# A change to a kernel

A Trainium2 kernel in raw Bass. Each change is traced through the code before it is run; then its result is given, and at the end why.

## The inputs

From the reference program:

~~~python
D_MODEL = 2048
BATCH = 1
SEQ = 256
DEPTH = 1
HEAD_DIM = 128
D_MIX = D_MODEL
GLA_HEADS = D_MIX // 2 // HEAD_DIM
GLA_DK = HEAD_DIM // 2
GLA_DV = HEAD_DIM
GLA_RANK = 16
GLA_TAU = 16.0
GLA_CHUNK = 64
FOX_HEADS = D_MIX // 4 // HEAD_DIM
FOX_BLOCK = 128
MEM_HEADS = 4
MEM_TOKENS = 256
N_OUT_HEADS = GLA_HEADS + FOX_HEADS + MEM_HEADS
D_FF = 4 * D_MODEL
EPS = 1e-6
N_MEM = 256
NSA_HEADS = 16
NSA_GROUPS = 4
NSA_HPG = NSA_HEADS // NSA_GROUPS
HEAD_DIM_2 = 64
NSA_WIDTH = NSA_HEADS * HEAD_DIM_2
KV_WIDTH = NSA_GROUPS * HEAD_DIM_2
CMP_LEN = 32
CMP_STRIDE = 16
CMP_HID = 2 * HEAD_DIM_2
SEL_BLK = 64
SEL_TOPN = 16
WIN = 512
Q_BLK = 128
FORCE_SCORE = 1e4
POOL_WINDOWS = (2, 4, 8, 16)
POOL_GROUPS = 4
POOL_WIDTH = D_MODEL // 2
POOL_GW = POOL_WIDTH // POOL_GROUPS
REL_BUCKETS = 32
REL_MAX_DIST = 2048
X_HEADS = 4
X_HEAD_DIM = 128
X_WIDTH = X_HEADS * X_HEAD_DIM
D_FF_2 = -(-8 * D_MODEL // (3 * 256)) * 256
_drawn_inputs = setup_inputs
def setup_inputs(seed=0):
    out = dict(first_inputs(seed))
    for name, value in second_inputs(seed + 1).items():
        if name != "x":
            out[name + "_2"] = value
    return out
def setup_inputs(seed=0):
    import zlib
    import numpy as np
    out = dict(_drawn_inputs(seed))
    spreads = {}
    factors = {'fox_q_norm_g': 8.0,
     'fox_k_norm_g': 8.0,
     'mem_norm_g': 6.809,
     'mem_q_norm_g': 8.0,
     'mem_k_norm_g': 8.0,
     'out_norm_g': 4.692,
     'mlp_norm_g': 2.924,
     'ln_ffn_post_2': 12.813,
     'cmp_pe_2': 16.68,
     'rel_bias_2': 7.553,
     'ln_mix_pre_2': 8.0,
     'ln_mix_post_2': 8.0,
     'ln_x_pre_2': 8.0,
     'ln_x_post_2': 8.0,
     'ln_mem_2': 8.0,
     'ln_ffn_pre_2': 3.119,
     'pool_scale_2': 8.0}
    for name, (base, spread) in spreads.items():
        noise = np.random.default_rng([zlib.crc32(name.encode()), seed]).standard_normal(out[name].shape)
        drawn = base * np.exp(spread * noise) if base else spread * noise
        out[name] = __import__('jax').numpy.asarray(drawn.astype(out[name].dtype))
    for name, factor in factors.items():
        out[name] = (out[name] * factor).astype(out[name].dtype)
    return out
~~~

## The kernel

This version passes the check below. Parts that the changes do not touch are left out, as marked.

~~~python
from contextlib import ExitStack
import numpy as np
import concourse.bass as bass
from concourse import mybir
F32 = mybir.dt.float32
F32R = mybir.dt.float32r
U32 = mybir.dt.uint32
BF16 = mybir.dt.bfloat16
ACT = mybir.ActivationFunctionType
ALU = mybir.AluOpType
AX = mybir.AxisListType.X
P = 128
# ... lines 13 to 15 left out
KB = D // P
NT = 512
CK = 4
SLOTS = 4
EPS = 1e-6
NEG = -1e30
GLA_H, GLA_DK, GLA_RANK, GLA_TAU = 8, 64, 16, 16.0
HD = 128
# ... lines 24 to 51 left out
def shape_constants():
    j, i = np.arange(P)[:, None], np.arange(P)[None, :]
    ident = (j == i).astype(np.float32)
    masks = [((j // (2 * w) == i // (2 * w)) & (j % (2 * w) < w) & (i % (2 * w) >= w)).astype(np.float32)
             for w in LEVELS] + [ident]
# ... lines 57 to 65 left out
    base = np.concatenate([ident, blocks, parts, *masks, causal, sel], 1)
# ... lines 67 to 76 left out
    return base, np.ascontiguousarray(bands), np.where(y > S - 1, REL_BUCKETS, bucket[y])
C_ID, C_BLK = 0, P
C_PART = C_BLK + 8
C_MASK = C_PART + 8
C_CAUSAL = C_MASK + 8 * P
C_SEL = C_CAUSAL + SB * S
C_ALL = C_SEL + 4 * (S + P) // 2
def hybrid_blocks_kernel(nc, a, c_base, c_bands, out):
    es = ExitStack()
    with es:
# ... lines 87 to 96 left out
        def sem(name):
            return es.enter_context(nc.semaphore(name))
        raw = sb("raw", [P, SLOTS, CK, NT])
        whi = sb("whi", [P, 4, 2, NT], F32R)
        wlo = sb("wlo", [P, 4, 2, NT], F32R)
# ... lines 102 to 110 left out
        base = sb("base", [P, C_ALL])
        mkv = sb("mkv", [P, SB, 1024])
        gains = sb("gains", [P, P + 16])
        gain_t, gain2_t = gains[:, 0:P], gains[:, P:P + 16]
# ... lines 115 to 119 left out
        mem_t = sb("mem_t", [P, KB, S], at=spots["mix"])
# ... lines 121 to 150 left out
        second = sb("second", [P, 8, HD], at=spots["xkv"] + 4096)
# ... lines 152 to 173 left out
        gw2 = sb("gw2", [GLA_RANK, 512], at=spots["stage_t"])
# ... lines 175 to 182 left out
        bias = sb("bias", [P, NSA_H, S], at=base_at + 4 * C_MASK)
# ... lines 184 to 206 left out
        assert base_at + 4 * C_MASK + 16384 <= spots["gains"]
        ident = base[:, C_ID:C_ID + P]
        blkmask = base[:, C_BLK:C_BLK + 8]
# ... lines 210 to 215 left out
            return v.rearrange("p (s n) -> p n s", s=2)
        def columns(n, cols=NT):
            return bank(n)[:, 0:cols].rearrange("p (n s) -> p s n", s=2)
        def streams(v):
            return v.rearrange("p (s n) -> p s n", s=2)
        gates = proj2[:, :, NGL:NU]
        w_loaded = [sem(f"w_loaded{i}") for i in range(SLOTS)]
# ... lines 223 to 232 stand in the diff
        n_sq, n_var, n_std, n_rstd = sem("norm_sq"), sem("norm_var"), sem("norm_std"), sem("norm_rstd")
        t_ps, t_y, t_hi, t_lo = sem("t_ps"), sem("t_y"), sem("t_hi"), sem("t_lo")
        dve_order, act_order = sem("dve_order"), sem("act_order")
        post_sq, post_var, post_std, post_done = sem("post_sq"), sem("post_var"), sem("post_std"), sem("post_done")
        a_tps, a_tsb = sem("att_tps"), sem("att_tsb")
        a_log, a_max, a_exp, a_pps, a_psb, a_o = (
            sem(n) for n in ("att_logits", "att_max", "att_exp", "att_pps", "att_psb", "att_o"))
        gla = {n: sem("gla_" + n) for n in ("turned", "gates", "logs", "d", "e", "q", "k", "zero",
# ... lines 241 to 243 left out
        hn = {n: sem("headnorm_" + n) for n in ("sq", "var", "std", "rstd", "rows")}
        hd = {n: sem("heads_" + n) for n in ("rows", "rowed", "logits", "max", "exp", "turned", "pt", "out", "copied", "sq", "rstd",
                                             "over", "mixed")}
        o_ps, o_hi, o_lo = sem("o_turned"), sem("o_hi"), sem("o_lo")
        u_row_done, u_tps, u_hi, u_lo, d_add = sem("u_row"), sem("u_tps"), sem("u_hi"), sem("u_lo"), sem("down_added")
        last_half, last_add = sem("last_half"), sem("last_added")
        ns = {n: sem("nsa_" + n) for n in ("dup", "tk", "xpe", "zero", "t2", "t2s", "hid", "gelu", "hidt", "hidr", "kv", "kvs", "t1", "t1s",
                                           "log", "sub", "exp", "gate", "p", "pps", "psb", "oc", "cmp", "yps", "ysb", "pool",
                                           "pooled")}
        nb = {n: sem("branch_" + n) for n in ("logits", "max", "exp", "scaled", "pt", "pt_act", "pt_dve", "pv", "y", "hi", "lo")}
        merge_gate, y1_done = sem("merge_gate"), sem("y1_done")
        xa = {n: sem("xattn_" + n) for n in ("scaled", "values", "hi", "lo")}
        silu_done = sem("silu_done")
        stored = sem("stored")
# ... lines 258 to 260 left out
        for name, tiles, chunks in (("memkv", 2, 4), ("in1", 2, 4), ("in1b", T1 - 1, 4), ("wout", 4, 4),
# ... lines 262 to 281 left out
        block = es.enter_context(nc.Block())
        w1 = {"memkv": a["w_mem_kv"], "xk": a["w_xkv_2"][0][:, 0:512], "xv": a["w_xkv_2"][0][:, 512:1024], "in1": a["w_in"], "wout": a["w_out"],
              "in2": a["w_in_2"][0], "mixo": a["w_mix_out_2"][0], "xq": a["w_xq_2"][0], "xo": a["w_xo_2"][0]}
        @block.sync
        def _(sp):
            def load(c, src, dst=None, i=None, chunks=0):
                more = 0 if i is None else i
                if c >= SLOTS:
                    sp.wait_ge(lo_done, q_after[c - SLOTS] + more * (2 * chunks))
                d = raw[:, c % SLOTS] if dst is None else dst
                sp.dma_start(d, src).then_inc(w_loaded[c % SLOTS], 16)
            def rows(w, r0, n, c0, cols=NT):
                return w[r0:r0 + n, c0:c0 + cols].rearrange("(k p) n -> p k n", p=P)
            def linear(name, first, last, kchunks=4):
                c0 = seg[name][0]
                for t in range(first, last):
                    for k in range(kchunks):
                        load(c0 + t * kchunks + k, rows(w1[name], k * CK * P, CK * P, t * NT))
            def looped(name, pairs):
                c0 = seg[name][0]
                linear(name, 0, 2)
                with sp.Fori(1, pairs) as i:
                    for j in range(8):
                        load(c0 + j, w1[name][(j % 4) * CK * P:(j % 4 + 1) * CK * P,
                                              bass.ds(i * (2 * NT) + (j // 4) * NT, NT)].rearrange("(k p) n -> p k n", p=P),
                             i=i, chunks=8)
            def tail(name, w, cols, n):
                c = seg[name][0]
                load(c, w[:, cols:cols + n].rearrange("(k p) n -> p k n", p=P),
# ... lines 311 to 318 stand in the diff
            sp.dma_start(raw[:, 1, 0:2], rows(w1["memkv"], 4 * P, 2 * P, 0)).then_inc(ld["second"], 16)
            load(1, rows(w1["memkv"], 6 * P, 2 * P, 0), raw[:, 1, 2:4])
            for k in range(2, 4):
                turned_memory(k)
                load(k, rows(w1["memkv"], k * CK * P, CK * P, 0))
            linear("memkv", 1, 2)
            c0 = seg["in1"][0]
            for t in range(2):
                for k in range(4):
                    load(c0 + 4 * t + k, rows(a["w_in"], k * CK * P, CK * P, t * HALF1, HALF1), raw[:, (c0 + k) % SLOTS, :, 0:HALF1])
            c0 = seg["in1b"][0]
            for t in range(T1 - 1):
                for k in range(4):
                    load(c0 + 4 * t + k, rows(a["w_in"], k * CK * P, CK * P, 2 * HALF1 + t * NT))
# ... lines 333 to 345 left out
            with sp.Fori(0, ng - 2) as i:
# ... lines 347 to 351 left out
            sp.wait_ge(pe_half, seg["in2"][1] + 4)
            for kv in range(2):
                sp.dma_start(cw1[kv][:], a["cmp_w1_2"][0, kv].rearrange("(l p) n -> p l n", p=P)).then_inc(cw1_loaded[kv], 16)
            linear("in2", 2, 6)
            sp.wait_ge(ns["hid"], 1)
            sp.dma_start(band[:].rearrange("p b w s -> p (b w s)"), c_bands).then_inc(band_loaded, 16)
            sp.dma_start(wpool[:].rearrange("p g k n -> p (g k) n"),
# ... lines 359 to 362 left out
            for k in range(4):
                load(c0 + k, rows(w1["in2"], k * CK * P, CK * P, (T2 - 1) * NT))
            c0 = seg["br"][0]
            for t in range(4):
                for k in range(2):
                    load(c0 + 4 * t + k, rows(a["w_br_attn_2"][0], k * 512, 512, t * NT))
                for k in range(2):
                    load(c0 + 4 * t + 2 + k, rows(a["w_br_pool_2"][0], k * 512, 512, t * NT))
# ... lines 371 to 386 left out
            with sp.Fori(0, ng - 2) as i:
# ... lines 388 to 391 left out
            for b in range(SB):
                for t in range(4):
                    sp.wait_ge(post_done, 16 + 4 * b + t + 1)
                    sp.dma_start(out[0, b * P:(b + 1) * P, t * NT:(t + 1) * NT], h[:, b, t * NT:(t + 1) * NT]).then_inc(stored, 16)
            sp.wait_ge(stored, 16 * SB * 4)
# ... lines 397 to 430 left out
        norm_loaded = [None] + [sem(f"{n}_loaded") for n in ("x", "mem2")]
# ... lines 432 to 438 left out
        FLAT = ((mem_t, G_MEM, x2hi, x2lo), (x_t, G_ATTN, xhi, xlo), (mem2_t, G_MEM2, x2hi, x2lo))
        def opening(groups, halves, group, half_):
            group(0)
            for j in range(groups):
                if j + 1 < groups:
                    group(j + 1)
                for k in range(2 * j, 2 * j + 2):
                    if k < halves:
# ... lines 447 to 449 left out
        @block.scalar
        def _(act):
            order = [0]
            def link(ins):
                order[0] += 1
                ins.then_inc(act_order, 1)
                act.wait_ge(act_order, order[0])
# ... lines 457 to 470 stand in the diff
                    act.wait_ge(w_loaded[c % SLOTS], 16 * (loads_before(c) + 1) + more * (16 * halves // 8))
                if q >= 4:
                    act.wait_ge(pe_half, q - 3 + more * halves)
                j = q % 2
                if kn_ is None:
                    return copy(whi[:, q % 4, :, 0:cols], raw[:, c % SLOTS, 2 * j:2 * j + 2, 0:cols]).then_inc(hi_done, 1)
                n = kn_ * KB // 2
                return copy(whi[:, q % 4].rearrange("p k n -> p (k n)")[:, 0:n],
                            raw[:, c % SLOTS].rearrange("p k n -> p (k n)")[:, j * n:(j + 1) * n]).then_inc(hi_done, 1)
# ... lines 480 to 517 left out
            def looped(name, pairs):
# ... lines 519 to 521 left out
                with act.Fori(1, pairs) as i:
                    for k in range(16):
                        hi(q0 + k, i=i, halves=16, chunk=c0 + k // 2)
# ... lines 525 to 550 left out
            def hi_group(quads, j, x):
                t0 = QUADS[quads][0]
                for k in range(2 * j, 2 * j + 2):
                    b, kb = quad_dst(quads, k)
                    act.wait_ge(t_y, t0 + k + 1)
                    copy(x[:, kb:kb + 4, b * P:(b + 1) * P],
                         stage_t[:, (t0 + k) % 2].rearrange("p (k n) -> p k n", n=P)).then_inc(t_hi, 1)
            def enter(quads, name, free=None, halves=8, first=None, early=False, ahead_=3):
# ... lines 559 to 564 left out
                def ahead(k):
                    if k + 4 < halves:
                        hi(q0 + k + 4, chunk=c0 + (k + 4) // 2)
                def begin(j):
# ... lines 569 to 573 left out
                    if j == 0 and halves > 2:
                        for k in range(ahead_, 4):
                            hi(q0 + k, chunk=c0 + k // 2)
                if halves > 2:
                    for k in range(ahead_):
                        hi(q0 + k, chunk=c0 + k // 2)
                opening(n // 2, halves, begin, ahead)
# ... lines 581 to 586 left out
            def load_post_gain(name):
                act.dma_start(post_gain[:], a[name][0:1, :].to_broadcast([P, D])).then_inc(ld["gain"], 16)
            def some(name, first, last, cols=NT):
                c0, q0, _ = seg[name]
                for k in range(first, last):
                    hi(q0 + k, chunk=c0 + k // 2, cols=cols)
            def flat_pair(n, j):
                src, g, x, _ = FLAT[n]
                act.wait_ge(first_flat if (n, j) == (0, 0) else flat_loaded[n][j // 2], 64 if n == 2 else 16)
                for kb in range(2 * j, 2 * j + 2):
                    ins = nc.scalar.activation(x[:, kb], src[:, kb], ACT.Copy, scale=gain_t[:, g + kb:g + kb + 1])
# ... lines 598 to 603 stand in the diff
                                     ).then_inc(feature_squared, 1)
# ... lines 605 to 610 stand in the diff
            feature_squares(3)
            some("memkv", 9, 12)
            for j in range(4):
                some("memkv", 12 + j, 13 + j)
                flat_pair(1, j)
                if j == 1:
                    act.wait_ge(n_var, 1)
                    nc.scalar.activation(s_std, s_var, ACT.Sqrt).then_inc(n_std, 1)
# ... lines 619 to 629 left out
            def exps(ps):
                for half_ in range(2):
                    act.wait_ge(a_max, half_ + 1)
                    for y in range(4 * half_, 4 * half_ + 4):
                        ins = nc.scalar.activation(pr[:, y], ps[:, y * S:(y + 1) * S], ACT.Exp, bias=s_neg[:, y:y + 1],
                                                   accum_out=s_sum[:, y:y + 1])
                ins.then_inc(a_exp, 1)
            def probs(ps):
                act.wait_ge(a_pps, 1)
                copy(pt[:, 0:4], ps[:, 0:1024].rearrange("p (x k n) -> p x k n", k=2, n=P)).then_inc(a_psb, 1)
# ... lines 640 to 648 left out
            def head_rows(m, dst, scale):
                act.wait_ge(hd["rows"], m)
                nc.scalar.activation(dst[:].rearrange("p x s -> p (x s)"), ps_b[:, 1024:2048], ACT.Copy, scale=scale).then_inc(hd["rowed"], 1)
            def head_exps(m, to):
                act.wait_ge(hd["max"], m)
                for y in range(4 * ((m - 1) % 2), 4 * ((m - 1) % 2) + 4):
                    keys = P if m <= 2 and y % 2 == 0 else S
                    src = to[:, y, 0:keys] if m <= 2 else head_ps(y)
                    ins = nc.scalar.activation(to[:, y, 0:keys], src, ACT.Exp, bias=s_neg[:, y:y + 1], accum_out=s_sum[:, y:y + 1])
                ins.then_inc(hd["exp"], 1)
            def head_probs(m, to):
                act.wait_ge(hd["turned"], m)
                c = 4 * ((m - 1) % 2)
                copy(to[:, c:c + 4], ps_b[:, 1024:2048].rearrange("p (x k n) -> p x k n", k=2, n=P)).then_inc(hd["pt"], 1)
# ... lines 663 to 716 left out
            def gla_sparse(n):
# ... lines 718 to 747 left out
                if n == 30:
                    nc.scalar.activation(gz[:], gz[:], ACT.Ln, bias=1.0).then_inc(gla["logs"], 1)
                    nc.scalar.activation(fct[:, 1], fct[:, 1], ACT.Ln, bias=1.0).then_inc(gla["logs"], 1)
                if n == 31:
                    act.wait_ge(gla["turned"], QK_TURNED)
                    copy(gkt[:].rearrange("p x s -> p (x s)"), ps_b[:, 1024:2048]).then_inc(gla["tsb"], 1)
# ... lines 754 to 824 left out
            def up_rows(g, i=None):
                more = 0 if i is None else i
                q = q0 + 8 if g == 0 else q0 + 16 + 16 * (g - 1)
                act.wait_ge(pe_half, q + more * 16)
                if g or i is not None:
                    act.wait_ge(u_tps, g + more)
# ... lines 831 to 839 left out
            def up_hi(g, i=None, base_=0, to=None, ps=None):
                more = 0 if i is None else i
                act.wait_ge(u_tps, base_ + g + 1 + more)
# ... lines 843 to 884 left out
            def sparse(n):
# ... lines 886 to 891 left out
                if n == 30:
                    act.wait_ge(ns["t2"], 1)
                    copy(nkt[:].rearrange("p j r s -> p (j r s)"), ps_b[:, 0:1024]).then_inc(ns["t2s"], 1)
# ... lines 895 to 911 left out
                if n == 61:
                    act.wait_ge(ns["oc"], 1)
                    copy(att_o[:, 0:4].rearrange("p x s -> p (x s)"), ps_b[:, 0:1024]).then_inc(ns["cmp"], 1)
                if n == 72:
                    act.wait_ge(ns["yps"], 1)
                    copy(yt[0][:].rearrange("p x s -> p (x s)"), ps_b[:, 0:1024]).then_inc(ns["ysb"], 1)
# ... lines 918 to 927 left out
                if x is not None:
# ... lines 929 to 931 left out
                    copy(probt[0][:], ps_b[:, 0:768]).then_inc(nb["pt_act"], 1)
            def branch_split(g):
# ... lines 934 to 940 left out
                copy(xhi[:, 2 * g:2 * g + 2], src).then_inc(nb["hi"], 1)
# ... lines 942 to 1006 left out
            for k in range(2):
                act.wait_ge(a_o, 1 + k)
                copy(xhi[:, 2 * k:2 * k + 2], bank(4 + k).rearrange("p (k n) -> p k n", n=S)).then_inc(xa["hi"], 1)
# ... lines 1010 to 1028 left out
            def gate_rows(g, i=None):
                more = 0 if i is None else i
                q = q0 + 8 if g == 0 else q0 + 24 + 24 * (g - 1)
                act.wait_ge(pe_half, q + more * 24)
                if g or i is not None:
                    act.wait_ge(u_row_done, gbase + g + more)
# ... lines 1035 to 1047 left out
            with act.Fori(0, ng - 2) as i:
                for k in range(24):
                    hi(q0 + 32 + k, i=i, halves=24, chunk=c0 + 16 + k // 2)
# ... lines 1051 to 1054 left out
            def last_hi(k):
# ... lines 1056 to 1058 left out
                to = whi_last[:, k] if k < 4 else whi[:, q % 4]
                copy(to, raw[:, c % SLOTS, 2 * (k % 2):2 * (k % 2) + 2]).then_inc(hi_done, 1)
# ... lines 1061 to 1077 left out
        @block.gpsimd
        def _(pool):
# ... lines 1080 to 1094 left out
            pool.dma_start(base[:, P:], c_base[:, P:]).then_inc(ld["base"], 16)
            pool.dma_start(pet[:], a["cmp_pe_t"]).then_inc(ld["cmp"], 16)
            pool.dma_start(cw2[:], a["cmp_w2_t"]).then_inc(ld["cmp"], 16)
            pool.dma_start(gw2[:], a["gla_a_w2"]).then_inc(ld["gw2"], 16)
            pool.dma_start(fbias[:], a["fox_f_b3"].rearrange("(r c) -> r c", c=1)).then_inc(ld["gw2"], 16)
            G = nc.gpsimd
            def normed_keys():
# ... lines 1102 to 1105 left out
                ins.then_inc(hn["rows"], 1)
# ... lines 1107 to 1112 left out
            def distance(l):
# ... lines 1114 to 1119 left out
                G.tensor_tensor(ge[:, l % 2].rearrange("p x (m t) -> p (x m) t", t=2 * w), v,
                                v[:, :, w - 1:w].to_broadcast([P, 4 * S // (2 * w), 2 * w]), ALU.subtract).then_inc(gla["d"], 1)
# ... lines 1122 to 1139 left out
            pool.dma_start(bias[:], a["bias"]).then_inc(ld["bias"], 16)
# ... lines 1141 to 1154 left out
        @block.vector
        def _(dve):
            order = [0]
            V = nc.vector
            def link(ins):
                order[0] += 1
                ins.then_inc(dve_order, 1)
                dve.wait_ge(dve_order, order[0])
            def lo(q, i=None, halves=0, chunk=None, kn_=None, cols=NT):
# ... lines 1164 to 1169 stand in the diff
                n = kn_ * KB // 2
                return V.tensor_tensor(wlo[:, q % 4].rearrange("p k n -> p (k n)")[:, 0:n],
                                       raw[:, c % SLOTS].rearrange("p k n -> p (k n)")[:, j * n:(j + 1) * n],
                                       whi[:, q % 4].rearrange("p k n -> p (k n)")[:, 0:n].bitcast(F32),
                                       ALU.subtract).then_inc(lo_done, 1)
            def q_end(name):
                names = list(seg)
# ... lines 1177 to 1252 left out
            def turned_rows(quads, j, gain):
                t0 = QUADS[quads][0]
                for k in range(2 * j, 2 * j + 2):
# ... lines 1256 to 1260 left out
                    if gain is None:
                        ins = V.tensor_copy(stage_t[:, (t0 + k) % 2], ps)
                    else:
                        ins = V.tensor_tensor(stage_t[:, (t0 + k) % 2].rearrange("p (k n) -> p k n", n=P),
                                              ps.rearrange("p (k n) -> p k n", n=P),
                                              gain[:, kb:kb + 4].unsqueeze(2).to_broadcast([P, 4, P]), ALU.mult)
                    ins.then_inc(t_y, 1)
            def lo_group(quads, j, x, low):
                t0 = QUADS[quads][0]
                for k in range(2 * j, 2 * j + 2):
                    b, kb = quad_dst(quads, k)
                    dve.wait_ge(t_hi, t0 + k + 1)
                    V.tensor_tensor(low[:, kb:kb + 4, b * P:(b + 1) * P],
                                    stage_t[:, (t0 + k) % 2].rearrange("p (k n) -> p k n", n=P),
                                    x[:, kb:kb + 4, b * P:(b + 1) * P].bitcast(F32), ALU.subtract).then_inc(t_lo, 1)
            def enter(quads, name, gain=None, halves=8, first=None, rows_of=None, late=False,
# ... lines 1277 to 1279 left out
                def group_rows(j):
                    turned_rows(quads, j, gain)
# ... lines 1282 to 1289 left out
                def ahead(k):
                    if k + 4 < halves:
                        lo(q0 + k + 4, chunk=c0 + (k + 4) // 2)
                def begin(j):
# ... lines 1294 to 1299 left out
                    elif j == 0 and halves > 2:
                        for k in range(ahead_, 4):
                            lo(q0 + k, chunk=c0 + k // 2)
                if halves > 2 and not late:
# ... lines 1304 to 1307 left out
                opening(n // 2, halves, begin, ahead)
            def post_gained(n):
                def evict(t, tile):
                    dve.wait_ge(ld["gain"], 16 * (n + 1))
# ... lines 1312 to 1321 left out
                                           ALU.add).then_inc(post_done, 1)
            def post_group(j):
                post_rows([(j, b) for b in range(SB)])
            def post_norm(n):
                dve.wait_ge(post_sq, SB * 4 * (n + 1))
                link(V.reduce_sum(s_psq, s_pp.rearrange("p (b t) -> p b t", t=4), axis=AX))
                V.tensor_scalar(s_pvar, s_psq, 1.0 / D, EPS, ALU.mult, ALU.add).then_inc(post_var, 1)
                dve.wait_ge(post_std, n + 1)
# ... lines 1330 to 1335 stand in the diff
            def some(name, first, last, cols=NT):
                c0, q0, _ = seg[name]
                for k in range(first, last):
                    lo(q0 + k, chunk=c0 + k // 2, cols=cols)
            def flat_pair(n, j):
                src, g, x, low = FLAT[n]
                dve.wait_ge(flat_hi, 8 * n + j + 1)
                for kb in range(2 * j, 2 * j + 2):
                    ins = V.scalar_tensor_tensor(low[:, kb], src[:, kb], gain_t[:, g + kb:g + kb + 1], x[:, kb].bitcast(F32),
                                                 ALU.mult, ALU.subtract)
                ins.then_inc(flat_lo, 1)
            for j in range(8):
                flat_pair(0, j)
                some("memkv", j, j + 1)
# ... lines 1350 to 1354 left out
            for j in range(3):
                add_features(j + 1)
                some("memkv", 8 + j, 9 + j)
            link(fold_features(2 * S))
            fold_features(S).then_inc(feature_summed, 1)
            some("memkv", 11, 12)
            for j in range(4):
                some("memkv", 12 + j, 13 + j)
# ... lines 1363 to 1401 left out
            def scores(l):
# ... lines 1403 to 1407 left out
                m = base[:, C_MASK + l * P:C_MASK + (l + 1) * P].bitcast(U32)
# ... lines 1409 to 1416 left out
            def head_maxima(m, to):
# ... lines 1418 to 1422 left out
                if m <= 2:
                    for y in range(first, first + 4):
                        b = y % 2
                        keys = S if b else P
                        ins = V.tensor_tensor_reduce(to[:, y, 0:keys], head_ps(y)[:, 0:keys],
                                                     base[:, C_CAUSAL + b * S:C_CAUSAL + b * S + keys], 1.0, 3 * NEG, ALU.add, ALU.max,
# ... lines 1429 to 1450 left out
            def out_lo(first):
                for kb in range(first, first + 4):
                    dve.wait_ge(o_hi, kb // 2 + 1)
                    V.scalar_tensor_tensor((olo_a if kb < 8 else olo_b)[:, kb], ps_b[:, (kb % 8) * S:(kb % 8 + 1) * S],
                                           gain_t[:, G_OUT + kb:G_OUT + kb + 1], ohi[:, kb].bitcast(F32), ALU.mult, ALU.subtract
                                           ).then_inc(o_lo, 1)
            def gla_sparse(n):
# ... lines 1458 to 1471 left out
                if n == 10:
                    dve.wait_ge(ld["gw2"], 32)
# ... lines 1474 to 1498 left out
                if n == 32:
                    dve.wait_ge(gla["logs"], 1)
                    link(V.scalar_tensor_tensor(gl[:], gl[:], 0.0, gz[:], ALU.min, ALU.subtract))
# ... lines 1502 to 1507 left out
                if n in (36, 37):
                    b = n - 36
                    if b == 0:
                        dve.wait_ge(gla["tsb"], 2)
                        dve.wait_ge(ld["base"], 16)
                        link(V.tensor_scalar(s_diag, s_diag, GLA_DK ** -0.5, None, ALU.mult))
                    ins = V.tensor_tensor(att[b][:], ident.unsqueeze(1).to_broadcast([P, 8, P]),
# ... lines 1515 to 1517 left out
                if n == 39:
                    first = base[0:FOX_ROWS, C_PART:C_PART + 1]
                    link(V.tensor_copy(fc_parts[:, 0], fct[:, 2]))
                    V.tensor_tensor(fct[:, 3], fct[:, 2], fc_parts[:, 0], ALU.subtract)
                    link(V.tensor_scalar(fct[:, 0], fct[:, 2], first, None, ALU.mult))
                    link(V.tensor_copy(fc_parts[:, 1], fct[:, 3]))
                if n == 40:
                    second_ = base[0:FOX_ROWS, C_PART + 1:C_PART + 2]
# ... lines 1526 to 1638 left out
            def up_lo(g, i=None, base_=0, pair=None, ps=None):
                more = 0 if i is None else i
                dve.wait_ge(u_hi, base_ + g + 1 + more)
                pair = ((uhi, ulo) if base_ else (muhi, mulo)) if pair is None else pair
                ps = ps_b[:, 1024:2048] if ps is None else ps
                V.tensor_tensor(pair[1][:].rearrange("p k (b n) -> p b k n", b=SB),
                                ps.rearrange("p (b k n) -> p b k n", b=SB, k=4),
                                pair[0][:].rearrange("p k (b n) -> p b k n", b=SB).bitcast(F32), ALU.subtract).then_inc(u_lo, 1)
# ... lines 1647 to 1753 left out
            def sparse(n):
# ... lines 1755 to 1758 left out
                if n == 21:
                    dve.wait_ge(ns["tk"], 1)
                    dve.wait_ge(ld["cmp"], 16 * 2)
# ... lines 1762 to 1786 left out
                if n == 49:
                    dve.wait_ge(ns["log"], 1)
                    dve.wait_ge(ld["bias"], 16)
# ... lines 1790 to 1796 left out
                    V.tensor_tensor(cview, cview, s_cmax.unsqueeze(2).to_broadcast([P, 32, 16]), ALU.subtract).then_inc(ns["sub"], 1)
# ... lines 1798 to 1810 left out
                if n == 61:
                    dve.wait_ge(ns["oc"], 1)
                    V.tensor_copy(att_o[:, 4:8].rearrange("p x s -> p (x s)"), ps_b[:, 1024:2048]).then_inc(ns["cmp"], 1)
# ... lines 1814 to 1836 left out
            def branch_split(g):
                dve.wait_ge(nb["hi"], g + 1)
                src = att_o[:, 2 * g:2 * g + 2] if g < 4 else yt[g // 2 - 2][:, 2 * (g % 2):2 * (g % 2) + 2]
                V.tensor_tensor(xlo[:, 2 * g:2 * g + 2], src, xhi[:, 2 * g:2 * g + 2].bitcast(F32), ALU.subtract).then_inc(nb["lo"], 1)
# ... lines 1841 to 1953 left out
            for k in range(2):
                dve.wait_ge(xa["hi"], k + 1)
                V.tensor_tensor(xlo[:, 2 * k:2 * k + 2], bank(4 + k).rearrange("p (k n) -> p k n", n=S),
                                xhi[:, 2 * k:2 * k + 2].bitcast(F32), ALU.subtract).then_inc(xa["lo"], 1)
# ... lines 1958 to 1978 left out
            def up_rows(g, i=None):
                more = 0 if i is None else i
                q = q0 + 16 if g == 0 else q0 + 32 + 24 * (g - 1)
                dve.wait_ge(pe_half, q + more * 24)
                dve.wait_ge(silu_done, sbase + 2 * g + 2 + more * 2)
                dve.wait_ge(u_tps, gbase + g + more)
# ... lines 1985 to 2012 left out
            def last_lo(k):
                q, c = q0 + k0 + 8 + k, c0 + (k0 + 8 + k) // 2
                dve.wait_ge(hi_done, q + 1)
                to, x = (wlo_last[:, k], whi_last[:, k]) if k < 4 else (wlo[:, q % 4], whi[:, q % 4])
                V.tensor_tensor(to, raw[:, c % SLOTS, 2 * (k % 2):2 * (k % 2) + 2], x.bitcast(F32), ALU.subtract).then_inc(lo_done, 1)
# ... lines 2018 to 2049 left out
            dve.wait_ge(ld["gain"], 16 * 3)
# ... lines 2051 to 2060 left out
            for t in range(4):
                last_sum(1, t)
                ins = last_gain(1, t)
            link(ins)
            last_rows(1)
        @block.tensor
        def _(pe):
            mm = nc.tensor.matmul
# ... lines 2069 to 2077 stand in the diff
                        x0, x1 = xh[:, kb, b * P:(b + 1) * P], low[:, kb, b * P:(b + 1) * P]
                        m0, m1 = walked(w0[:, j, 0:cols]), walked(w1_[:, j, 0:cols])
                        mm(o, x0, m0, start=first and j == 0, stop=False)
                        mm(o, x0, m1, start=False, stop=False)
                        ins = mm(o, x1, m0, start=False, stop=last and j == len(kbs) - 1)
                ins.then_inc(pe_half, 1)
            def free(t, i=None, tiles=0):
                if t >= 2:
                    pe.wait_ge(evicted, t - 1 + (0 if i is None else i * tiles))
            def tile(name, t, kchunks=4, kb0=0, i=None, tiles=0, halves=0, ahead=None, behind={}, x=(None, None), cols=NT):
# ... lines 2088 to 2091 left out
                for k in range(n):
                    if k == n - 2 and ahead is not None:
                        ahead()
                    half(q0 + t * n + k, (2 * (g % 2), 2 * (g % 2) + 1), (kb0 + 2 * k, kb0 + 2 * k + 1), k == 0, k == n - 1,
                         i=i, halves=halves, xh=x[0], xl=x[1], cols=cols)
                    if k in behind:
                        behind[k]()
            def looped(name, pairs):
                tile(name, 1)
                with pe.Fori(1, pairs) as i:
                    tile(name, 0, i=i, tiles=2, halves=16)
                    tile(name, 1, i=i, tiles=2, halves=16)
            def tail(name, n, halves=range(2)):
                c0, q0, t0 = seg[name]
                if 0 in halves:
                    free(t0)
                o = bank(2 * (t0 % 2))[0:n, 0:S]
                for k in halves:
                    q = q0 + k
                    pe.wait_ge(lo_done, q + 1)
                    w0, w1_ = (w[:, q % 4].rearrange("p k n -> p (k n)")[:, 0:8 * n].rearrange("p (k n) -> p k n", n=n) for w in (whi, wlo))
# ... lines 2113 to 2118 left out
            def turn_tail(nth, name, n, src=stage_t[:, 0]):
                pe.wait_ge(tail_sb, nth)
                rows_ = bank(2 * (seg[name][2] % 2) + 1)
                for b in range(SB):
                    ins = nc.tensor.transpose(rows_[:, b * n:(b + 1) * n], src[0:n, b * P:(b + 1) * P], base[0:n, C_ID:C_ID + n])
                ins.then_inc(tail_ps, 1)
            def turn_group(quads, src, ready, j):
                t0 = QUADS[quads][0]
                ready(j)
                for k in range(2 * j, 2 * j + 2):
# ... lines 2129 to 2132 left out
                    for m in range(4):
                        ins = nc.tensor.transpose(o[:, m * P:(m + 1) * P], src[:, b, (kb + m) * P:(kb + m + 1) * P], ident)
                    ins.then_inc(t_ps, 1)
            def enter(quads, name, src, ready, halves=8, early=False):
# ... lines 2137 to 2141 left out
                def first_half(k):
                    g, per = (tile0 + k // 4, 4) if name == "br" else (tile0, halves)
# ... lines 2144 to 2151 left out
                opening(n // 2, halves, group, first_half)
# ... lines 2153 to 2162 left out
            flat_tile(0, "memkv", (x2hi, x2lo))
# ... lines 2164 to 2168 left out
            tile("memkv", 1, x=(x2hi, x2lo), behind={3: feature_sums})
            flat_tile(1, "in1", (xhi, xlo), HALF1)
            pe.wait_ge(ld["ident"], 16)
# ... lines 2172 to 2186 left out
            def head_turn(src):
                for x in range(4):
                    for b in range(SB):
                        ins = nc.tensor.transpose(ps_b[:, 1024 + x * S + b * P:1024 + x * S + (b + 1) * P], src[:, b, x * P:(x + 1) * P], ident)
                ins.then_inc(hd["rows"], 1)
            def head_logits(m, heads=range(2)):
                forget = m <= 2
                for hh in (2 * ((m - 1) % 2) + k for k in heads):
                    for b in range(SB):
# ... lines 2196 to 2198 left out
                        if forget:
                            one = base[0:FOX_ROWS, C_SEL:C_ALL].bitcast(BF16)[:, hh * (S + P):(hh + 1) * (S + P)]
# ... lines 2201 to 2205 left out
            def head_probs(m, src):
                pe.wait_ge(hd["exp"], m)
                for y in range(4 * ((m - 1) % 2), 4 * ((m - 1) % 2) + 4):
                    for k in range(1 if m <= 2 and y % 2 == 0 else 2):
                        ins = nc.tensor.transpose(head_ps(y)[:, k * P:(k + 1) * P], src[:, y, k * P:(k + 1) * P], ident)
# ... lines 2211 to 2218 left out
            def out_turn(src, kb0, first):
                for kb in range(first, first + 4):
                    for b in range(SB):
                        c = (kb % 8) * S + b * P
                        ins = nc.tensor.transpose(ps_b[:, c:c + P], src[:, b, (kb - kb0) * P:(kb - kb0 + 1) * P], ident)
                ins.then_inc(o_ps, 1)
            def gla_sparse(n):
# ... lines 2226 to 2228 left out
                if n == 19:
                    pe.wait_ge(evicted, seg["in1b"][2])
                    for m, (col, rank) in enumerate(((GA, GLA_RANK), (FF, FOX_ROWS))):
                        for b in range(SB):
                            ins = nc.tensor.transpose(bank(4 + m)[0:rank, b * P:(b + 1) * P], proj1[:, b, col:col + rank], ident)
                    ins.then_inc(gla["turned"], 1)
                if n == 23:
                    pe.wait_ge(gla["gates"], GA_COPIED)
                    pe.wait_ge(ld["gw2"], 32)
                    for x in range(4):
                        ins = mm(ps_b[:, 1024 + x * S:1024 + (x + 1) * S], gw2[:, x * P:(x + 1) * P], gat[:], start=True, stop=True)
                    ins.then_inc(gla["turned"], 1)
                if n == 28:
# ... lines 2242 to 2244 left out
                    for m, col in enumerate((GQ, GK)):
                        for x in range(4):
                            for b in range(SB):
                                ins = nc.tensor.transpose(ps_b[:, m * 1024 + x * S + b * P:m * 1024 + x * S + (b + 1) * P],
                                                          proj1[:, b, col + x * P:col + (x + 1) * P], ident)
# ... lines 2250 to 2258 left out
                if n == 46:
                    pe.wait_ge(hd["rowed"], 2)
                    pe.wait_ge(gla["gates"], FOX_SUMS)
                    pe.wait_ge(ld["base"], 16)
# ... lines 2263 to 2283 left out
                if n == 66:
                    pe.wait_ge(hd["rowed"], 3)
                    pe.wait_ge(hn["rows"], 1)
# ... lines 2287 to 2355 left out
            def u_transposes(g, i=None, base_=0, ps=None):
                more = 0 if i is None else i
                pe.wait_ge(u_row_done, base_ + g + 1 + more)
                if base_ or g or i is not None:
                    pe.wait_ge(u_lo, base_ + g + more)
# ... lines 2361 to 2446 left out
            def sparse(n):
# ... lines 2448 to 2473 left out
                if n == 32:
                    pe.wait_ge(ns["gelu"], 2)
                    nc.tensor.transpose(bank(7)[:, 0:P], hidt[:], ident).then_inc(ns["hidt"], 1)
# ... lines 2477 to 2534 left out
                if x is not None:
                    if x == 0:
                        pe.wait_ge(ns["cmp"], 2)
# ... lines 2538 to 2651 left out
            def ffn_group(g, i=None):
                more = 0 if i is None else i
                ffn_downs(q0 + 32 + 24 * g, g, i)
                pe.wait_ge(silu_done, sbase + 2 * g + 4 + more * 2)
# ... lines 2656 to 2672 left out
            for b in range(SB):
                if b:
                    pe.wait_ge(d_add, dbase + 4 * (ng - 1))
                for t in range(4):
                    o = bank((2, 3, 0, 1)[t] if b == 0 else 4 + t)
                    for k in range(2 * t, 2 * t + 2):
                        q = q0 + k0 + 8 + k
                        pe.wait_ge(lo_done, q + 1)
# ... lines 2681 to 2711 left out
def kernel(**inputs):
# ... lines 2713 to 2716 left out
    base, bands, index = shape_constants()
# ... lines 2718 to 2730 left out
~~~

## The check

Each version is built for the chip and then run in the instruction-level simulator with its race detector on. The run must end, and the outputs must be finite and agree with the reference within bounds. A version can fail by a data race, a semaphore race, a deadlock, NaN or inf, wrong values, a read of memory that it has not written, or a refusal by the build. The simulator fills memory that was never written with NaN and refuses most reads of bytes that still belong to an earlier tile.

## Change 1, to the kernel above

~~~diff
--- before.py
+++ after.py
@@ -223,10 +223,10 @@
         cw1_loaded = [sem(f"cw1_loaded{i}") for i in range(2)]
         band_loaded, wpool_loaded = sem("band_loaded"), sem("wpool_loaded")
         hi_done, lo_done, pe_half, evicted = sem("hi_done"), sem("lo_done"), sem("pe_half"), sem("evicted")
-        ld = {n: sem(f"ld_{n}") for n in ("ident", "gains", "base", "gw2", "bias", "cmp", "gain", "first", "second")}
+        ld = {n: sem(f"ld_{n}") for n in ("ident", "gains", "base", "gw2", "bias", "cmp", "gain", "block", "first", "second")}
         gain_sb, table_in = sem("gain_sb"), sem("table_in")
         feature_squared, feature_summed = sem("feature_squared"), sem("feature_summed")
-        first_flat = sem("first_flat")
+        first_flat, first_block = sem("first_flat"), sem("first_block")
         flat_hi, flat_lo = sem("flat_hi"), sem("flat_lo")
         flat_loaded = [[sem(f"{n}_flat{j}") for j in range(4)] for n in ("mem", "x")] + [[sem("mem2_flat")] * 4]
         tail_sb, tail_ps = sem("tail_turning"), sem("tail_turned")
@@ -311,8 +311,8 @@
                      raw[:, c % SLOTS].rearrange("p k n -> p (k n)")[:, 0:KB * n].rearrange("p (k n) -> p k n", n=n))
             def turned_memory(j):
                 sp.dma_start(mem_t[:, 4 * j:4 * j + 4], a["mem_t"][:, 4 * j:4 * j + 4]).then_inc(flat_loaded[0][j], 16)
-            sp.dma_start(mem_t[:, 0:2], a["mem_t"][:, 0:2]).then_inc(first_flat, 16)
-            sp.dma_start(raw[:, 0, 0:2], rows(w1["memkv"], 0, 2 * P, 0)).then_inc(ld["first"], 16)
+            sp.dma_start(raw[:, 0, 0:1], rows(w1["memkv"], 0, P, 0)).then_inc(ld["block"], 16)
+            sp.dma_start(raw[:, 0, 1:2], rows(w1["memkv"], P, P, 0)).then_inc(ld["first"], 16)
             sp.dma_start(mem_t[:, 2:4], a["mem_t"][:, 2:4]).then_inc(flat_loaded[0][0], 16)
             load(0, rows(w1["memkv"], 2 * P, 2 * P, 0), raw[:, 0, 2:4])
             turned_memory(1)
@@ -457,14 +457,15 @@
             def copy(o, i):
                 return nc.scalar.copy(o, i)
             act.dma_start(gains[:], a["gains_t"]).then_inc(ld["gains"], 16)
+            act.dma_start(mem_t[:, 0:2], a["mem_t"][:, 0:2]).then_inc(first_flat, 16)
             act.wait_ge(table_in, 1)
             copy(small[:, 254:256], small[:, 252:254])
-            act.dma_start(base[:, 0:P], c_base[:, 0:P]).then_inc(ld["ident"], 16)
             def hi(q, i=None, halves=0, chunk=None, kn_=None, cols=NT):
                 c = chunk
                 more = 0 if i is None else i
                 if q == 0:
                     act.wait_ge(ld["first"], 16)
+                    return copy(whi[:, 0, 1], raw[:, 0, 1]).then_inc(hi_done, 1)
                 elif q == 2:
                     act.wait_ge(ld["second"], 16)
                 else:
@@ -598,6 +599,8 @@
                 ins.then_inc(flat_hi, 1)
             def memkv_out(t):
                 evict(t, 8 * (t + 1), lambda b: mkv[:, b, t * NT:(t + 1) * NT], 0)
+            act.wait_ge(ld["block"], 16)
+            copy(whi[:, 0, 0], raw[:, 0, 0]).then_inc(first_block, 1)
             act.wait_ge(ld["gains"], 16)
             def feature_squares(j):
                 nc.scalar.activation(feature_sq[:, j], mem_t[:, 4 * j:4 * j + 4].rearrange("p k s -> p (k s)"), ACT.Square
@@ -605,6 +608,8 @@
             for j in range(8):
                 flat_pair(0, j)
                 some("memkv", j, j + 1)
+                if j == 0:
+                    act.dma_start(base[:, 0:P], c_base[:, 0:P]).then_inc(ld["ident"], 16)
                 if j > 4:
                     feature_squares(j - 5)
             some("memkv", 8, 9)
@@ -1164,6 +1169,8 @@
                 more = 0 if i is None else i
                 dve.wait_ge(hi_done, q + 1 + more * halves)
                 j, c = q % 2, chunk
+                if q == 0:
+                    return V.tensor_tensor(wlo[:, 0, 1], raw[:, 0, 1], whi[:, 0, 1].bitcast(F32), ALU.subtract).then_inc(lo_done, 1)
                 if kn_ is None:
                     return V.tensor_tensor(wlo[:, q % 4, :, 0:cols], raw[:, c % SLOTS, 2 * j:2 * j + 2, 0:cols],
                                            whi[:, q % 4, :, 0:cols].bitcast(F32), ALU.subtract).then_inc(lo_done, 1)
@@ -1330,6 +1337,8 @@
                 link(V.reciprocal(s_prstd, s_pstd))
             V.memset(small[:, 252:254], 1.0).then_inc(table_in, 1)
             V.memset(stage_t[:, 0, 0:S + P], 0.0).then_inc(table_in, 1)
+            dve.wait_ge(first_block, 1)
+            V.tensor_tensor(wlo[:, 0, 0], raw[:, 0, 0], whi[:, 0, 0].bitcast(F32), ALU.subtract).then_inc(first_block, 1)
             dve.wait_ge(ld["gains"], 16)
             V.tensor_scalar(gain2_t[:, G_FQ:G_FQ + 3:2], gain2_t[:, G_FQ:G_FQ + 3:2], HD ** -0.5, None, ALU.mult).then_inc(gain_sb, 1)
             dve.wait_ge(gain_sb, 1)
@@ -2069,9 +2078,15 @@
             def half(q, banks, kbs, first, last, i=None, halves=0, xh=None, xl=None, cols=NT):
                 xh, xl = (xhi, xlo) if xh is None else (xh, xl)
                 more = 0 if i is None else i
-                pe.wait_ge(lo_done, q + 1 + more * halves)
+                if q:
+                    pe.wait_ge(lo_done, q + 1 + more * halves)
                 w0, w1_ = whi[:, q % 4], wlo[:, q % 4]
                 for j, kb in enumerate(kbs):
+                    if q == 0:
+                        if j == 0:
+                            pe.wait_ge(first_block, 2)
+                        else:
+                            pe.wait_ge(lo_done, 1)
                     for b in range(SB):
                         o = bank(banks[b])[:, 0:cols]
                         low = xl[kb // 8] if isinstance(xl, tuple) else xl
~~~

### Trace

1. Hunks in order.
 - Semaphores: `ld["block"]` and `first_block` are new.
 - SP: the `mem_t[:, 0:2]` load leaves; the first weight load splits into `raw[:, 0, 0:1]` (on `ld["block"]`) and `raw[:, 0, 1:2]` (on `ld["first"]`).
 - ACT head: gains the `mem_t[:, 0:2]` load on `first_flat`, loses the `base[:, 0:P]` load; `hi(0)` now copies only `whi[:, 0, 1]` and returns.
 - ACT, before the gains wait: copies `raw[:, 0, 0]` to `whi[:, 0, 0]`, raising `first_block`.
 - ACT loop: the `base[:, 0:P]` load is issued after trip j = 0.
 - DVE: `lo(0)` makes only `wlo[:, 0, 1]`; a new instruction after the memsets makes `wlo[:, 0, 0]` and raises `first_block`.
 - PE `half`: for q = 0 the opening `lo_done` wait becomes `first_block` >= 2 at j = 0 and `lo_done` >= 1 at j = 1.

2. Do the split loads bring the right rows? `rows(w, 0, P, 0)` is `w[0:128, 0:512]` viewed as [128, 1, 512], matching `raw[:, 0, 0:1]`. `rows(w, P, P, 0)` is rows 128 to 255 for `raw[:, 0, 1:2]`. The old `(k p)` view put the same rows at k = 0 and k = 1. The third load, rows 256 to 511 into `raw[:, 0, 2:4]`, is unchanged and still raises `w_loaded[0]` once. The count that `hi(1)` awaits is therefore untouched.

3. Does each piece of slot 0 have a waited writer? Block 0: ACT runs `act.wait_ge(ld["block"], 16)` before its copy. Block 1: `hi(0)` runs `act.wait_ge(ld["first"], 16)`. Each DMA has its own semaphore with a single 16. The Trainium skill's page on DMA says only the full 16 means that the data landed, and that two DMAs in flight sharing a semaphore confuse the count; neither wait falls into that.

4. Values of `first_block`: ACT's copy makes it 1. DVE holds at `dve.wait_ge(first_block, 1)`, then its subtraction makes it 2. PE waits for 2. DVE's increment cannot precede the wait for 1, so that wait can be met only by ACT's copy. PE's 2 needs both. Nothing clears it, and its use sits under q == 0; the later segments printed start from their own `q0`. No ambiguous increment exists.

5. Does PE see both operands at j = 0? It reads `whi[:, 0, 0]` (ACT, before value 1) and `wlo[:, 0, 0]` (DVE, value 2, issued after seeing value 1). Both are ordered before its matmuls. At j = 1, `pe.wait_ge(lo_done, 1)` needs `lo(0)`, which held at `hi_done` >= 1. That `hi_done` comes from the copy of `whi[:, 0, 1]`. The activation operands for kb 0 and 1 are awaited in `flat_tile`, whose body is left out; the diff touches no count there. Assuming `flat_tile` passes kb 0 and 1 as j = 0 and 1, as `tile` does, block j meets row block kb.

6. Could `lo_done` reach 1 without block 1? Its first increment is `lo(0)` in `some("memkv", 0, 1)`; the new DVE subtraction raises `first_block` instead. The count remains one per half, so `half(1)` still needs 2, and `hi_done` likewise remains one per half.

7. Reuse of slots. `hi(4)` rewrites `whi[:, 0]` after `pe_half` >= 1, raised by the last matmul of half 0, after its j = 1 group. TensorE matmuls complete in program order by the skill's tensor-engine page, so j = 0 is finished as well. `lo(4)` rewrites `wlo[:, 0]` after `hi_done` >= 5, which follows that same wait.

8. Reuse of `raw` slot 0: load c = 4 waits `lo_done` for `q_after[0]`, reached by later halves. Is the new DVE read of `raw[:, 0, 0]` surely over? It stands earlier on DVE than `lo(0)`, a strict FIFO engine. Independently, ordering by semaphore also exists further on: `lo(4)` sits behind PE's `first_block` >= 2, but the c = 4 load need not. The direct cover is DVE's next instructions: `dve.wait_ge(ld["gains"], 16)` does not name that read, so the cover is queue order, a pipeline whose elements leave in sequence, before `lo(0)` and `lo(1)` complete. ACT's own read of block 0 is named by `first_block` 1, which DVE waited for.

9. Deadlock at the start? DVE: two memsets (`table_in` 1, 2), then the wait on `first_block`. ACT: two DMAs, `table_in` >= 1, a table copy, `ld["block"]`, then the copy. ACT needs only DVE's first memset, which precedes DVE's wait. SP issues the block load first with no wait. DVE's later `gain_sb` work is not awaited in ACT's printed lines before its block copy. No cycle appears.

10. The moved `mem_t[:, 0:2]`: its one load still raises `first_flat` by 16. `flat_pair(0, 0)` waits `first_flat`; trip 1 waits `flat_loaded[0][0]` for columns 2:4. `feature_squares(0)` runs at j = 5, after both on ACT. DVE's `flat_pair` follows through `flat_hi`. The SP loads into `mem_t` name other columns, so the two queues write disjoint bytes.

11. The later `base[:, 0:P]` load: `pe.wait_ge(ld["ident"], 16)` stands after `flat_tile(1, ...)` and before the identity transposes printed. ACT reaches the issue after `hi(0)`, which needs only loads and its own `flat_pair`, so PE's wait is met. DVE reads `ident` at n = 36 after `gla["tsb"]`, raised by ACT after PE transposes, hence after that wait. `base[:, P:]` is another range with its own semaphore.

12. Legality and limits. The new copy and subtraction are [128, 512] SBUF operations, float32 into F32R, as before per block. The subtraction's two inputs both start at partition 0, so the quadrant hazard does not arise. Tallying the printed semaphores gives roughly 160 plus the unseen `gla` names, below the 256 on the core, of which some are reserved; two more likely fit.

13. Weighing: no fault is found. The riskiest new access is PE's early read of `wlo[:, 0, 0]` and `whi[:, 0, 0]`, closed by `pe.wait_ge(first_block, 2)`; second is the `raw[:, 0, 0]` reuse, covered by DVE's FIFO order ahead of `lo_done`. The forecast is a pass, with the unseen `flat_tile` body as the residual doubt.

Verdict before the run: it passes the check (chance of passing: 94 in 100).

### Result

The version passed the check. It also gave the right result on a Trainium2 chip.

## Why change 1 passed

A near version failed with a semaphore race:

~~~text
SemaphoreRace: Activation (I-807) waits for semaphore $119 ld_first >= 16, which can be met by SP (I-158) (incremented it to 16) and also by SP (I-159) (incremented it to 32): on hardware the wait may pass after either.
~~~

From that version to this one:

~~~diff
--- before.py
+++ after.py
@@ -224,5 +224,5 @@
         band_loaded, wpool_loaded = sem("band_loaded"), sem("wpool_loaded")
         hi_done, lo_done, pe_half, evicted = sem("hi_done"), sem("lo_done"), sem("pe_half"), sem("evicted")
-        ld = {n: sem(f"ld_{n}") for n in ("ident", "gains", "base", "gw2", "bias", "cmp", "gain", "first", "second")}
+        ld = {n: sem(f"ld_{n}") for n in ("ident", "gains", "base", "gw2", "bias", "cmp", "gain", "block", "first", "second")}
         gain_sb, table_in = sem("gain_sb"), sem("table_in")
         feature_squared, feature_summed = sem("feature_squared"), sem("feature_summed")
@@ -312,6 +312,6 @@
             def turned_memory(j):
                 sp.dma_start(mem_t[:, 4 * j:4 * j + 4], a["mem_t"][:, 4 * j:4 * j + 4]).then_inc(flat_loaded[0][j], 16)
-            for k in range(2):
-                sp.dma_start(raw[:, 0, k:k + 1], rows(w1["memkv"], k * P, P, 0)).then_inc(ld["first"], 16)
+            sp.dma_start(raw[:, 0, 0:1], rows(w1["memkv"], 0, P, 0)).then_inc(ld["block"], 16)
+            sp.dma_start(raw[:, 0, 1:2], rows(w1["memkv"], P, P, 0)).then_inc(ld["first"], 16)
             sp.dma_start(mem_t[:, 2:4], a["mem_t"][:, 2:4]).then_inc(flat_loaded[0][0], 16)
             load(0, rows(w1["memkv"], 2 * P, 2 * P, 0), raw[:, 0, 2:4])
@@ -465,5 +465,5 @@
                 more = 0 if i is None else i
                 if q == 0:
-                    act.wait_ge(ld["first"], 32)
+                    act.wait_ge(ld["first"], 16)
                     return copy(whi[:, 0, 1], raw[:, 0, 1]).then_inc(hi_done, 1)
                 elif q == 2:
@@ -600,5 +600,5 @@
             def memkv_out(t):
                 evict(t, 8 * (t + 1), lambda b: mkv[:, b, t * NT:(t + 1) * NT], 0)
-            act.wait_ge(ld["first"], 16)
+            act.wait_ge(ld["block"], 16)
             copy(whi[:, 0, 0], raw[:, 0, 0]).then_inc(first_block, 1)
             act.wait_ge(ld["gains"], 16)
~~~

The place most easily broken is the split of one weight load into two transfers that are in flight together, each with its own early reader. ACT copies block 0 after `act.wait_ge(ld["block"], 16)` and block 1 after `act.wait_ge(ld["first"], 16)`. Each semaphore gets exactly one 16, so each wait names one transfer.

In the near version both transfers raised `ld["first"]`, and the block-0 copy waited for 16. The message says that wait can be met by SP I-158 (to 16) and also by SP I-159 (to 32). It names the wait on `ld_first >= 16`, which in the differing lines is the one before the copy of `raw[:, 0, 0]`. The rule comes from the message, and the DMA page gives the chip's reason: two DMAs in flight that share a semaphore fill each other's count, so 16 need not mean that block 0 has landed. ACT could then split a block still partly stale (on a chip, not run).

Downstream, `pe.wait_ge(first_block, 2)` needs ACT's copy and then DVE's subtraction, since DVE increments only after `dve.wait_ge(first_block, 1)`; the second block stays behind `lo_done` >= 1.

The trace in hindsight. The forecast was right. Step 3 decided it: separate semaphores with a single 16 each, and the shared-semaphore hazard named, which is exactly the near version's failure. Steps 4 and 5 close the chain to PE.

Step 12's tally of roughly 160 is too high: the printed names come to 147, the eight printed `gla` names among them; that two more fit is borne out by the pass. Step 8 is loose: it rests the reuse of `raw[:, 0, 0]` on DVE queue order. The load of chunk 4 waits on `lo_done`, raised by DVE instructions issued after that read. Step 5 rested on the left-out body of `flat_tile`, step 12 on unseen semaphore lists; the pass settles both for the simulator, and the right result on a chip agrees.

To carry over. When one DMA is split so that a first part can be used early, give each part in flight its own semaphore, and check that every transfer on a semaphore that a wait does not count is ordered after that wait or after the transfers that the wait counts.
